# Retention, latent attention and product-key expert layer over prompt and sample tiles

A Trainium2 kernel in raw Bass, and a series of changes to it. Each change is traced through the code, then its result is given.

The kernel runs one layer over five tiles of 128 rows, four of prompt and one of eight decode sequences of sixteen rows. PE, ACT and DVE each walk the same list `STEPS` for every tile: retention, latent attention, output projection, and the product-key search that picks 128 experts per row. After each step an engine runs some units: in tile 0 these are the remaining input projections, and later they are the expert picks of the previous tile, two picks per unit, accumulated in `acc` from rows that Pool gathers into eight slots of `rows`. SP loads weights, projections and the decode caches, and stores results. The engines are ordered only by explicit semaphores, and the scratch tensor `work` is laid out anew for each stage.

## The inputs

The reference program's inputs, by name, type and shape:

~~~text
x_prompt: float32 [1, 512, 1024]
x_sample: float32 [8, 16, 1024]
cache_mla_ckv: float32 [1, 8, 256, 256]
cache_mla_krope: float32 [1, 8, 256, 32]
state_retention: float32 [1, 8, 8, 64, 64]
ln1_w: float32 [1, 1024]
w_in: float32 [1, 1024, 2592]
ret_gn_w: float32 [1, 512]
mla_q_norm_w: float32 [1, 256]
mla_w_uq: float32 [1, 256, 8, 96]
mla_kv_norm_w: float32 [1, 256]
mla_w_uk: float32 [1, 256, 8, 64]
mla_w_uv: float32 [1, 256, 8, 64]
w_o: float32 [1, 1024, 1024]
ln2_w: float32 [1, 1024]
peer_w_q: float32 [1, 1024, 2048]
peer_sub_keys: float32 [1, 8, 2, 128, 128]
peer_u: float32 [1, 16384, 1024]
peer_v: float32 [1, 16384, 1024]
lnf_w: float32 [1024]
~~~

## The kernel

This version passes the check below. Parts that the changes do not touch are left out, as marked.

~~~python
from contextlib import ExitStack
import numpy as np
import concourse.bass as bass
from concourse import mybir
F32 = mybir.dt.float32
U32 = mybir.dt.uint32
ALU = mybir.AluOpType
ACT = mybir.ActivationFunctionType
AX_X = mybir.AxisListType.X
P = 128
D_MODEL = 1024
SEQ = 512
DEC_BATCH = 8
DEC_SEQ = 16
PAST = 256
CHUNK = 64
EPS = 1e-6
HEADS = 8
HD = 64
ROPE = 32
RANK = 256
QD = HD + ROPE
IN_COLS = 4 * HEADS * HD + 2 * RANK + ROPE
PROMPT_TILES = SEQ // P
TILES = PROMPT_TILES + 1
SAMPLE = PROMPT_TILES
KD = D_MODEL // P
KEYS = 128
TOPK = 16
EXPERTS = KEYS * KEYS
HP = 2 * HEADS
PICKS = HEADS * TOPK
SLOTS = 8
ROUNDS = PICKS // SLOTS
GROUP = 2
GROUPS = SLOTS // GROUP
SCALE = float(QD) ** -0.5
OFF_Q, OFF_K, OFF_V, OFF_G = 0, 512, 1024, 1536
OFF_CQ, OFF_CKV, OFF_KPE = 2048, 2304, 2560
MASKED = -1e30
LOWEST = -3.0e38
STEPS = ([("rotate", 0, 1), ("turn_qk", 0, 1), ("ret_scores", 0, 1), ("ret_sums", 0, 2), ("ret_norm", 0, 1),
          ("silu", 0, 1), ("stats", 0, 1), ("latents", 0, 1), ("turn_c", 0, 2), ("q_rope", 0, 1),
          ("q_nope", 0, 1), ("q_lat", 0, 1), ("q_lat", 1, 1)]
         + [("attend", i, 1) for i in range(HEADS + 3)]
         + [("values_up", 0, 2), ("turn_mix", 0, 2)]
         + [("w_o", i, 1) for i in range(4)]
         + [("residual", 0, 1), ("norm2", 0, 1), ("turn_x2", 0, 2)]
         + [("query", i, 1) for i in range(HEADS + 2)]
         + [("pairs", 0, 1)] + [("best", i, 1) for i in range(4)]
         + [("places", 0, 1), ("picks", 0, 1), ("picks", 1, 1), ("gates", 0, 1)])
UNITS = PICKS // GROUP
LAST_UNITS = UNITS - sum(n for _, _, n in STEPS)
assert LAST_UNITS >= 0
def log_decay():
    return np.log1p(-np.exp2(-5.0 - np.arange(HEADS)))
def tables():
    pos = np.concatenate([np.arange(SEQ), PAST + np.tile(np.arange(DEC_SEQ), DEC_BATCH)]).astype(np.float32)
    def angles(half):
        inv = (np.float32(10000.0) ** (-np.arange(half, dtype=np.float32) / half)).astype(np.float32)
        a = (pos[:, None] * inv[None, :]).astype(np.float32).astype(np.float64)
        lay = lambda m: np.ascontiguousarray(m.astype(np.float32).reshape(TILES, P, half).transpose(1, 0, 2))
        return lay(np.cos(a)), lay(np.sin(a))
    lg = log_decay()
    k_scale = HD ** -0.5
    i = np.arange(P)
    gap = np.abs(i[:, None] - i[None, :])
    seen = (i[:, None] // CHUNK) <= (i[None, :] // CHUNK)
    same = (i[:, None] // DEC_SEQ) == (i[None, :] // DEC_SEQ)
    decay = np.exp(lg[None, :, None] * gap[:, None, :]) * k_scale
    d_prompt = decay * seen[:, None, :]
    d_sample = decay * same[:, None, :]
    s = i % DEC_SEQ
    own = (i[:, None] // DEC_SEQ == np.arange(DEC_BATCH)[None, :]).astype(np.float64)
    q_prompt = np.exp(lg[None, :] * (i[:, None] + 1.0))
    q_sample = np.exp(lg[None, :] * (s[:, None] + 1.0))[:, :, None] * own[:, None, :]
    k_prompt = np.exp(lg[None, :] * (P - 1.0 - i[:, None])) * k_scale
    k_sample = np.exp(lg[None, :] * (DEC_SEQ - 1.0 - s[:, None])) * k_scale
    cos64, sin64 = angles(HD // 2)
    cos32, sin32 = angles(ROPE // 2)
    out = dict(cos64=cos64, sin64=sin64, cos32=cos32, sin32=sin32, d_prompt=d_prompt, d_sample=d_sample,
               q_prompt=q_prompt, q_sample=q_sample, k_prompt=k_prompt, k_sample=k_sample, own=own,
               s_decay=np.tile(np.exp(lg * P)[None, :], (HD, 1)), ident=np.eye(P),
               count16=np.tile(np.arange(TOPK)[None, :], (P, 1)))
    return {k: np.ascontiguousarray(v.astype(np.float32)) for k, v in out.items()}
def build(nc, a, out):
    g_sample = [float(np.exp(v * DEC_SEQ)) for v in log_decay()]
    ctx = ExitStack()
    with ctx:
        def sb(name, shape, dt=F32):
            return ctx.enter_context(nc.sbuf_tensor(name, shape, dt))
        def sem(name):
            return ctx.enter_context(nc.semaphore(name))
        proj_d = nc.dram_tensor("proj_d", (TILES, P, IN_COLS), F32, kind="Internal").ap()
        rows = sb("rows", [P, SLOTS, 2 * D_MODEL])
        WB = 3
        wblk = sb("wblk", [P, WB, D_MODEL])
        PJ, MIX, R = 0, 3104, 4128
# ... lines 99 to 108 left out
        q_prompt = sb("q_prompt", [P, HEADS])
        q_sample = sb("q_sample", [P, HEADS, DEC_BATCH])
        k_prompt = sb("k_prompt", [P, HEADS])
        k_sample = sb("k_sample", [P, HEADS])
        own = sb("own", [P, DEC_BATCH])
        s_decay = sb("s_decay", [HD, HEADS])
        count16 = sb("count16", [P, TOPK])
# ... lines 116 to 125 left out
        krt = keys_all[0:ROPE, 2048:2560]
        st_in = [keys_all[0:HD, 512 * i:512 * i + 512].rearrange("p (b e) -> p b e", b=DEC_BATCH) for i in range(2)]
        st_out = [keys_all[0:HD, 1024 + 512 * i:1536 + 512 * i].rearrange("p (b e) -> p b e", b=DEC_BATCH)
                  for i in range(2)]
        state = sb("state", [HD, HEADS, HD])
# ... lines 131 to 135 left out
        DR = 4
# ... lines 137 to 143 left out
        def wv(lo, n, parts=P, dt=None):
            return work[0:parts, lo:lo + n]
        def three(ap, k):
            return ap.rearrange("p (k n) -> p k n", k=k)
        flat_rows = rows[:, :, :].rearrange("p s n -> p (s n)")
        xt = three(flat_rows[:, 0:TILES * D_MODEL], KD)
# ... lines 150 to 162 left out
        osq = wv(R + 6144, 512)
        vmask = [three(wv(R + 6656 + 512 * i, 512), DEC_BATCH) for i in range(2)]
        ost = [three(wv(R + 7680, 512), DEC_BATCH)] * 2
        sgm = wv(R + 8192, 512)
        cqn = wv(R, 256)
# ... lines 168 to 178 left out
        qlat = wv(R + 3776, 2048).rearrange("p (k h n) -> p k h n", k=2, h=HEADS)
        qlat_s = wv(R + 3776, 2048).rearrange("p (k b m) -> p k b m", k=2, b=DEC_BATCH)
        prob_t = [wv(R + 5824 + 512 * i, 512) for i in range(2)]
        olat = wv(R + 6848, 2048).rearrange("p (k h n) -> p k h n", k=2, h=HEADS)
        mix_t = three(wv(R + 1728, 1024), KD)
        ca_t = [three(wv(PJ + 1536 * i, 512), 2) for i in range(2)]
        ca = [three(wv(PJ + 1536 * i + 512, 512), 2) for i in range(2)]
        ca_r = [wv(PJ + 1536 * i + 1024, 256, ROPE) for i in range(2)]
        ca_n = [wv(PJ + 1536 * i + 1280, 256, DEC_SEQ) for i in range(2)]
        x2_t = three(wv(R, 1024), KD)
        pq_t = three(wv(R + 1024, 2048), HP)
# ... lines 190 to 195 left out
        tif = three(wv(MIX + 512, 256), HP)
        bv = three(wv(MIX + 768, 128), HEADS)
        bj = three(wv(MIX + 896, 128).bitcast(U32), HEADS)
        sm = [wv(R + 128 * i, 128) for i in range(8)]
        F = [ctx.enter_context(nc.psum_tensor(f"F{i}", [P, 512], F32)) for i in range(4)]
        acc = ctx.enter_context(nc.psum_tensor("acc", [P, D_MODEL], F32))
        xps = ctx.enter_context(nc.psum_tensor("xps", [P, D_MODEL], F32))
        def f4(i, parts=P):
            return F[i][0:parts, :].rearrange("p (k n) -> p k n", k=4)
        def f8(i, parts=P):
            return F[i][0:parts, :].rearrange("p (k n) -> p k n", k=8)
        xt_in, xs_in, consts_in, small_in = (sem("xt0_in"), sem("xt_in")), sem("xs_in"), sem("consts_in"), sem("small_in")
        win_in = [sem(f"win_in{i}") for i in range(2)]
        stored = [sem(f"stored{i}") for i in range(4)]
        pj_in, xres_in, wblk_in = sem("pj_in"), sem("xres_in"), [sem(f"wblk_in{i}") for i in range(WB)]
        dmask_in = sem("dmask_in")
        st_landed = [sem(f"st_landed{i}") for i in range(2)]
        st_stored = [sem(f"st_stored{i}") for i in range(2)]
        keys_in = [sem(f"keys_in{i}") for i in range(2)]
        values_in = [sem(f"values_in{i}") for i in range(2)]
        outs_done = sem("outs_done")
        new_ckv_out = sem("new_ckv_out")
        y_out = sem("y_out")
        sq_done, ms1, root1, rstd1_ok = sem("sq_done"), sem("ms1"), sem("root1"), sem("rstd1_ok")
        xt_ok, mm_in, ev_in = sem("xt_ok"), sem("mm_in"), sem("ev_in")
        dve_step, act_step = sem("dve_step"), sem("act_step")
        qk_ok, tr_qk, ev_qk = sem("qk_ok"), sem("tr_qk"), sem("ev_qk")
        mm_s, ev_s, mm_oi, mm_os, mm_up = sem("mm_s"), sem("ev_s"), sem("mm_oi"), sem("mm_os"), sem("mm_up")
        mm_ss, ev_ss, mm_su, ev_su, vm_ok = sem("mm_ss"), sem("ev_ss"), sem("mm_su"), sem("ev_su"), sem("vm_ok")
        kd_ok, state_ok = sem("kd_ok"), sem("state_ok")
        ms_gn, root_gn, eg_ok = sem("ms_gn"), sem("root_gn"), sem("eg_ok")
        y_ok = sem("y_ok")
        ms_c, root_c, c_ok, kpe_ok = sem("ms_c"), sem("root_c"), sem("c_ok"), sem("kpe_ok")
        tr_c, ev_c, mm_pe, qpe_ok = sem("tr_c"), sem("ev_c"), sem("mm_pe"), sem("qpe_ok")
        mm_qn, ev_qn, tr_pe, ev_pe, mm_ql, ev_ql = (sem("mm_qn"), sem("ev_qn"), sem("tr_pe"), sem("ev_pe"),
                                                    sem("mm_ql"), sem("ev_ql"))
        mm_sc, nm_ok, exp_ok, p_ok = sem("mm_sc"), sem("nm_ok"), sem("exp_ok"), sem("p_ok")
        tr_p, ev_pt, mm_pv, ev_pv = sem("tr_p"), sem("ev_pt"), sem("mm_pv"), sem("ev_pv")
        mm_mo, ev_mo, tr_mix, ev_mix, mm_wo, h_ok = (sem("mm_mo"), sem("ev_mo"), sem("tr_mix"), sem("ev_mix"),
                                                     sem("mm_wo"), sem("h_ok"))
        wblk_used = sem("wblk_used")
        ms_2, root_2, x2_ok, tr_x2, ev_x2 = sem("ms_2"), sem("root_2"), sem("x2_ok"), sem("tr_x2"), sem("ev_x2")
        ev_pq, mm_ps, ev_ps = sem("ev_pq"), sem("mm_ps"), sem("ev_ps")
        bd_ok, be_ok, picks_ok = sem("bd_ok"), sem("be_ok"), sem("picks_ok")
        idx_here, rows_free = sem("idx_here"), sem("rows_free")
        rows_in = [sem(f"rows_in{i}") for i in range(SLOTS)]
        xps_ok, dot_ok, gel_ok, wgt_ok, diag_ok = (sem("xps_ok"), sem("dot_ok"), sem("gel_ok"), sem("wgt_ok"),
                                                   sem("diag_ok"))
        sq_f, ms_f, root_f, y_done = sem("sq_f"), sem("ms_f"), sem("root_f"), sem("y_done")
        items = [(cb, 0) for cb in range(6)] + [(cb, t) for cb in range(6) for t in range(1, TILES)]
        NIN = len(items)
        banks = [acc[:, 0:512], acc[:, 512:1024], xps[:, 0:512], xps[:, 512:1024]]
        width = [512] * 5 + [ROPE]
        N_SMALL = 7
        stores = [16 * len(range(6 + (i - 6) % 4, NIN, 4)) for i in range(4)]
        def nkeys(t):
            return P * (t + 1) if t < SAMPLE else PAST + DEC_SEQ
        def pieces(t):
            return [(P * j, min(P, nkeys(t) - P * j)) for j in range((nkeys(t) + P - 1) // P)]
        block = ctx.enter_context(nc.Block())
        @block.sync
        def _(sp):
            sp.dma_start(xt[:, :, 0:P], a["x_t"][:, :, 0:P]).then_inc(xt_in[0], 16)
            sp.dma_start(ln1[:, :], a["ln1"]).then_inc(xt_in[0], 16)
            sp.dma_start(xs, a["x_all"].rearrange("(t p) d -> p t d", p=P)).then_inc(xs_in, 16)
            for dst, name in ((cos64, "cos64"), (sin64, "sin64"), (cos32, "cos32"), (sin32, "sin32"),
                              (q_sample, "q_sample"), (dmask, "d_prompt")):
                sp.dma_start(dst[:, :, :], a[name]).then_inc(consts_in, 16)
            for dst, name in ((q_prompt, "q_prompt"), (k_prompt, "k_prompt"), (k_sample, "k_sample"), (own, "own"),
                              (s_decay, "s_decay"), (count16, "count16"), (ident, "ident"), (gnw, "gn"),
# ... lines 266 to 272 left out
            def store_y(t):
                sp.wait_ge(y_done, t + 1)
                dst = out["y_prompt"][P * t:P * t + P, :] if t < SAMPLE else out["y_sample"]
                sp.dma_start(dst, hbuf[:, t % 2, :]).then_inc(y_out, 16)
            for t in range(TILES):
# ... lines 278 to 294 left out
                if t < SAMPLE:
                    sp.dma_start(out["ckv_p"][P * t:P * t + P, :], ckv[:, t, :]).then_inc(outs_done, 16)
                else:
                    sp.dma_start(out["ckv_s"], ckvn_s).then_inc(new_ckv_out, 16)
                sp.wait_ge(kpe_ok, t + 1)
                dst = out["kr_p"][P * t:P * t + P, :] if t < SAMPLE else out["kr_s"]
                sp.dma_start(dst, kpe).then_inc(outs_done, 16)
                if t >= 2:
                    store_y(t - 2)
                    sp.wait_ge(y_out, 16 * (t - 1))
                sp.dma_start(hbuf[:, t % 2, :], a["x_all"][P * t:P * t + P, :]).then_inc(xres_in, 16)
                if 1 <= t < SAMPLE:
                    sp.dma_start(pj, proj_d[t + 1]).then_inc(pj_in, 16)
                if t == SAMPLE - 1:
                    sp.wait_ge(ev_s, 2 * SAMPLE)
                    sp.dma_start(dmask[:, :, :], a["d_sample"]).then_inc(dmask_in, 16)
                if t == SAMPLE:
                    sp.wait_ge(new_ckv_out, 16)
                    for b in range(DEC_BATCH + 2):
                        if b < DEC_BATCH:
                            if b >= 2:
                                sp.wait_ge(mm_sc, SAMPLE * HEADS + b - 1)
                            s = keys_in[b % 2]
                            sp.dma_start(ca_t[b % 2], a["cache_t"][b]).then_inc(s, 16)
                            sp.dma_start(ca_r[b % 2], a["cache_rt"][b]).then_inc(s, 16)
                        if b >= 2:
                            c = b - 2
                            if c >= 2:
                                sp.wait_ge(mm_pv, SAMPLE * HEADS + c - 1)
                            s = values_in[c % 2]
                            sp.dma_start(ca[c % 2], a["cache"][c].rearrange("(k p) c -> p k c", p=P)
                                         ).then_inc(s, 16)
                            sp.dma_start(ca_n[c % 2], out["ckv_s"][DEC_SEQ * c:DEC_SEQ * c + DEC_SEQ, :]
                                         ).then_inc(s, 16)
                for i in range(KD + HP):
                    n = t * (KD + HP) + i
                    if n >= WB:
                        sp.wait_ge(wblk_used, n - WB + 1)
                    src = a["w_o"][P * i:P * i + P, :] if i < KD else a["w_q"][i - KD]
                    sp.dma_start(wblk[:, n % WB, :], src).then_inc(wblk_in[n % WB], 16)
                if t == 0:
                    for i in range(4):
                        sp.wait_ge(stored[i], stores[i])
                    sp.dma_start(pj, proj_d[1]).then_inc(pj_in, 16)
            store_y(SAMPLE - 1)
            store_y(SAMPLE)
            sp.wait_ge(y_out, 16 * TILES)
            sp.wait_ge(outs_done, 16 * (1 + SAMPLE + TILES))
            for i in range(2):
                sp.wait_ge(st_stored[i], 16 * HEADS // 2)
        @block.gpsimd
        def _(pool):
            for n in range(12):
# ... lines 348 to 350 left out
                pool.dma_start(win[n % 2][:, :, 0:width[cb]],
                               a["w_in"][:, 512 * cb:512 * cb + width[cb]].rearrange("(k p) n -> p k n", p=P)
                               ).then_inc(win_in[n % 2], 16)
            pool.wait_ge(mm_in, NIN)
            for i in range(4):
                pool.wait_ge(stored[i], stores[i])
            for t in range(TILES):
                pool.wait_ge(picks_ok, t + 1)
                with pool.Fori(0, ROUNDS // 2) as r2:
                    for half in range(2):
# ... lines 361 to 373 left out
        def _(pe):
# ... lines 375 to 391 left out
            def turn_qk(t):
                pe.wait_ge(qk_ok, t + 1)
                for g in range(4):
                    dst = f4(g, HD)
                    for i in range(4):
                        last = tr(dst[:, i, :], qk[:, HD * (4 * g + i):HD * (4 * g + i + 1)], ident[:, :])
                    last.then_inc(tr_qk, 1)
            def ret_scores(t):
                pe.wait_ge(ev_qk, 4 * (t + 1))
                for g in range(2):
                    for i in range(4):
                        h = 4 * g + i
                        last = mm(f4(g)[:, i, :], k_t[:, h, :], q_t[:, h, :], start=True, stop=True)
                    last.then_inc(mm_s, 1)
# ... lines 406 to 437 left out
            def turn_c(t):
                kv_new = ckv[:, t, :] if t < SAMPLE else ckvn_s
                pe.wait_ge(c_ok, t + 1)
                pe.wait_ge(kpe_ok, t + 1)
                for k in range(2):
                    tr(f4(2)[:, k, :], cqn[:, P * k:P * k + P], ident[:, :])
                    tr(f4(2)[:, 2 + k, :], kv_new[:, P * k:P * k + P], ident[:, :])
                tr(F[3][0:ROPE, 0:P], kpe, ident[:, :]).then_inc(tr_c, 1)
            def q_rope(t):
                pe.wait_ge(ev_c, t + 1)
                for k in range(2):
                    last = mm(F[0][:, 0:256], cq_t[:, k, :], w4[:, k, :, HD:QD], start=(k == 0), stop=(k == 1))
                last.then_inc(mm_pe, 1)
            def q_nope(t):
                for g in range(2):
                    for i in range(4):
                        for k in range(2):
                            last = mm(f4(1 + g, HD)[:, i, :], w4[:, k, 4 * g + i, 0:HD], cq_t[:, k, :],
                                      start=(k == 0), stop=(k == 1))
                    last.then_inc(mm_qn, 1)
# ... lines 458 to 470 left out
                    for i in range(4):
                        h = 4 * g + i
                        last = mm(f4(bank)[:, i, :], w_ukt[:, h, P * k:P * k + P], qn_t[:, h, :],
                                  start=True, stop=True)
                    last.then_inc(mm_ql, 1)
            def scores(t, u):
                n = t * HEADS + u
                if u == 0:
                    pe.wait_ge(ev_ql, 4 * (t + 1))
                if u >= 2:
                    pe.wait_ge(exp_ok, n - 1)
                nk = nkeys(t)
                dst = F[u % 2]
                if t < SAMPLE:
                    for k in range(2):
                        mm(dst[:, 0:nk], qlat[:, k, u, :], ckvt[:, k, 0:nk], start=(k == 0), stop=False)
                    last = mm(dst[:, 0:nk], qpe_t[:, u, :], krt[:, 0:nk], start=False, stop=True)
                else:
                    pe.wait_ge(keys_in[u % 2], 32 * (u // 2 + 1))
                    cut = slice(DEC_SEQ * u, DEC_SEQ * u + DEC_SEQ)
                    for k in range(2):
                        mm(dst[:, 0:PAST], qlat_s[:, k, u, :], ca_t[u % 2][:, k, :], start=(k == 0), stop=False)
                    mm(dst[:, 0:PAST], qpe_t[:, u, :], ca_r[u % 2], start=False, stop=True)
                    for k in range(2):
                        mm(dst[:, PAST:nk], qlat_s[:, k, u, :], ckvt_s[:, k, cut], start=(k == 0), stop=False)
                    last = mm(dst[:, PAST:nk], qpe_t[:, u, :], krt_s[:, cut], start=False, stop=True)
                last.then_inc(mm_sc, 1)
            def turn_probs(t, u):
                n = t * HEADS + u
                pe.wait_ge(p_ok, n + 1)
                if u >= 1:
                    pe.wait_ge(ev_pt, n)
                for j, (lo, w) in enumerate(pieces(t)):
                    last = tr(F[2][0:w, P * j:P * j + P], prob[u % 2][:, lo:lo + w], ident[:, :])
                last.then_inc(tr_p, 1)
            def values(t, u):
                n = t * HEADS + u
                pe.wait_ge(ev_pt, n + 1)
                if t == SAMPLE:
                    pe.wait_ge(values_in[u % 2], 32 * (u // 2 + 1))
                if u >= 1:
                    pe.wait_ge(ev_pv, n)
                for k in range(2):
                    for j, (lo, w) in enumerate(pieces(t)):
                        if t < SAMPLE:
                            lhs = ckv[:, j, P * k:P * k + P]
                        else:
                            lhs = ca[u % 2][:, j, P * k:P * k + P] if j < 2 else ca_n[u % 2][:, P * k:P * k + P]
                        last = mm(F[3][:, P * k:P * k + P], lhs, prob_t[u % 2][0:w, P * j:P * j + P],
                                  start=(j == 0), stop=(j == len(pieces(t)) - 1))
                last.then_inc(mm_pv, 1)
            def values_up(t):
                pe.wait_ge(ev_pv, HEADS * (t + 1))
                for h in range(HEADS):
                    for k in range(2):
                        last = mm(f8(0)[:, h, :], olat[:, k, h, :], w_uv[:, k, HD * h:HD * h + HD],
                                  start=(k == 0), stop=(k == 1))
                last.then_inc(mm_mo, 1)
            def turn_mix(t):
                pe.wait_ge(y_ok, t + 1)
                for g in range(2):
                    if g == 1:
                        pe.wait_ge(ev_mo, t + 1)
                    for i in range(4):
                        k = 4 * g + i
                        last = tr(f4(1 + g)[:, i, :], mix[:, P * k:P * k + P], ident[:, :])
                    last.then_inc(tr_mix, 1)
# ... lines 538 to 547 left out
            def turn_x2(t):
                pe.wait_ge(x2_ok, t + 1)
                for g in range(2):
                    for i in range(4):
                        k = 4 * g + i
                        last = tr(f4(1 + g)[:, i, :], xn2[:, t % 2, P * k:P * k + P], ident[:, :])
                    last.then_inc(tr_x2, 1)
# ... lines 555 to 568 left out
            def key_scores(t, g):
                pe.wait_ge(ev_pq, 4 * t + g + 1)
                if g >= 2:
                    pe.wait_ge(ev_ps, 4 * t + g - 1)
                for i in range(4):
                    hp = 4 * g + i
                    last = mm(f4(1 + g % 2)[:, i, :], pq_t[:, hp, :], subk[:, hp, :], start=True, stop=True)
                last.then_inc(mm_ps, 1)
            def first_sum(t):
                if t >= 1:
                    pe.wait_ge(y_done, t)
                else:
                    pe.wait_ge(ev_in, NIN)
                for c in range(2):
                    mm(acc[:, 512 * c:512 * c + 512], ident[:, :], hbuf[:, t % 2, 512 * c:512 * c + 512],
                       start=True, stop=False, skip_group_check=True)
            def add_pick(j, s):
                pe.wait_ge(diag_ok, j * SLOTS + s + 1)
                for c in range(2):
                    last = mm(acc[:, 512 * c:512 * c + 512], diag[:, s % DR, :],
                              rows[:, s, D_MODEL + 512 * c:D_MODEL + 512 * c + 512],
                              start=False, stop=False, skip_group_check=True)
                last.then_inc(rows_free, 1)
            def unit(t, n):
                if t == 0:
                    if 6 + n < NIN:
                        project_in(6 + n)
                    return
                if n == 0:
                    first_sum(t - 1)
                for i in range(GROUP):
                    pick = n * GROUP + i
                    add_pick((t - 1) * ROUNDS + pick // SLOTS, pick % SLOTS)
            pe.sem_inc(rows_free, SLOTS)
            for t in range(TILES):
                n = 0
                for step, i, units in STEPS:
                    if step == "turn_qk":
                        turn_qk(t)
# ... lines 608 to 617 left out
                    elif step == "q_lat":
                        q_lat(t, i)
                    elif step == "attend":
                        if i < HEADS:
                            scores(t, i)
                        if i >= 3:
                            values(t, i - 3)
                        if 2 <= i < HEADS + 2:
                            turn_probs(t, i - 2)
                    elif step == "values_up":
                        values_up(t)
                    elif step == "turn_mix":
                        turn_mix(t)
                    elif step == "w_o":
                        w_o(t, i)
                    elif step == "turn_x2":
                        turn_x2(t)
                    elif step == "query":
                        if i < HEADS:
                            query(t, i)
                        if i >= 2 and i % 2 == 0:
                            key_scores(t, i // 2 - 1)
                    for _ in range(units):
                        unit(t, n)
                        n += 1
# ... lines 643 to 650 left out
        def _(act):
# ... lines 652 to 674 left out
            def turn_qk(t):
                for g in range(4):
                    act.wait_ge(tr_qk, 4 * t + g + 1)
                    dst = (q_t, q_t, k_t, k_t)[g][:, 4 * (g % 2):4 * (g % 2) + 4, :]
                    copy(dst, f4(g, HD)).then_inc(ev_qk, 1)
                nc.scalar.activation(sgm, pj[:, OFF_G:OFF_G + 512], ACT.Exp, scale=-1.0).then_inc(eg_ok, 1)
            def spread_copy(t, dst, g, src):
                if t < SAMPLE:
                    return copy(dst[:, 4 * g:4 * g + 4, :], src)
                by_seq = dst.rearrange("p b (h s) -> p b h s", h=HEADS)[:, :, 4 * g:4 * g + 4, :]
                return copy(by_seq, src.rearrange("p h (b s) -> p b h s", b=DEC_BATCH))
            def turn_c(t):
                act.wait_ge(tr_c, t + 1)
                copy(cq_t, f4(2)[:, 0:2, :])
                kt, rt = (ckvt[:, :, P * t:P * t + P], krt[:, P * t:P * t + P]) if t < SAMPLE else (ckvt_s, krt_s)
                copy(kt, f4(2)[:, 2:4, :])
                copy(rt, F[3][0:ROPE, 0:P]).then_inc(ev_c, 1)
            def q_nope(t):
                for g in range(2):
                    act.wait_ge(mm_qn, 2 * t + g + 1)
                    copy(qn_t[:, 4 * g:4 * g + 4, :], f4(1 + g, HD)).then_inc(ev_qn, 1)
# ... lines 696 to 713 left out
            def copy_probs(t, u):
                n = t * HEADS + u
                act.wait_ge(tr_p, n + 1)
                if u >= 2:
                    act.wait_ge(mm_pv, n - 1)
                full = [q for q in pieces(t) if q[1] == P]
                last = copy(prob_t[u % 2][:, 0:P * len(full)], F[2][:, 0:P * len(full)])
                if t == SAMPLE:
                    last = copy(prob_t[u % 2][0:DEC_SEQ, PAST:PAST + P], F[2][0:DEC_SEQ, PAST:PAST + P])
                last.then_inc(ev_pt, 1)
            def copy_values(t, u):
                act.wait_ge(mm_pv, t * HEADS + u + 1)
                src = F[3][:, 0:256].rearrange("p (k n) -> p k n", k=2)
                if t < SAMPLE:
                    copy(olat[:, :, u, :], src).then_inc(ev_pv, 1)
                else:
                    for k in range(2):
                        last = copy(olat[:, k, :, DEC_SEQ * u:DEC_SEQ * u + DEC_SEQ],
                                    src[:, k, :].rearrange("p (h s) -> p h s", h=HEADS))
                    last.then_inc(ev_pv, 1)
            def values_up(t):
                act.wait_ge(mm_mo, t + 1)
                copy(mix[:, 512:1024], F[0][:, :]).then_inc(ev_mo, 1)
            def turn_mix(t):
                for g in range(2):
                    act.wait_ge(tr_mix, 2 * t + g + 1)
                    copy(mix_t[:, 4 * g:4 * g + 4, :], f4(1 + g)).then_inc(ev_mix, 1)
            def turn_x2(t):
                for g in range(2):
                    act.wait_ge(tr_x2, 2 * t + g + 1)
                    copy(x2_t[:, 4 * g:4 * g + 4, :], f4(1 + g)).then_inc(ev_x2, 1)
            def copy_queries(t, g):
                act.wait_ge(wblk_used, t * (KD + HP) + KD + 4 * g + 4)
                copy(pq_t[:, 4 * g:4 * g + 4, :], f4(3 if g % 2 == 0 else 0)).then_inc(ev_pq, 1)
            def copy_key_scores(t, g):
                act.wait_ge(mm_ps, 4 * t + g + 1)
                copy(sc[:, 4 * g:4 * g + 4, :], f4(1 + g % 2)).then_inc(ev_ps, 1)
            def weights(t, j, g, gate_at):
# ... lines 752 to 754 left out
                act.wait_ge(gel_ok, j * GROUPS + g + 1)
                act.wait_ge(picks_ok, t + 1)
                for i in range(GROUP):
                    s = GROUP * g + i
# ... lines 759 to 766 left out
            def finish(t):
                act.wait_ge(rows_free, SLOTS + PICKS * (t + 1))
                act.wait_ge(dot_ok, GROUPS * ROUNDS * (t + 1))
                nc.scalar.activation(xps[:, :], acc[:, :], ACT.Square, accum_out=stat[:, 36:37]).then_inc(sq_f, 1)
                act.wait_ge(ms_f, t + 1)
                nc.scalar.activation(stat[:, 38:39], stat[:, 37:38], ACT.Sqrt).then_inc(root_f, 1)
            def unit(t, n):
                if t == 0:
                    if 6 + n < NIN:
                        project_in(6 + n)
                    return
                r, g = divmod(n, GROUPS)
                weights(t - 1, (t - 1) * ROUNDS + r, g,
# ... lines 780 to 782 left out
            for t in range(TILES):
                n = 0
                for step, i, units in STEPS:
                    if step == "turn_qk":
                        turn_qk(t)
# ... lines 788 to 797 left out
                    elif step == "q_lat":
                        q_lat(t, i)
                    elif step == "attend":
                        if 1 <= i <= HEADS:
                            exps(t, i - 1)
                        if i >= 3:
                            copy_values(t, i - 3)
                        if 2 <= i < HEADS + 2:
                            copy_probs(t, i - 2)
                    elif step == "values_up":
                        values_up(t)
                    elif step == "turn_mix":
                        turn_mix(t)
                    elif step == "norm2":
                        act.wait_ge(ms_2, t + 1)
# ... lines 813 to 820 left out
                    elif step == "picks" and i == 0:
                        act.wait_ge(bd_ok, t + 1)
                        nc.scalar.activation(sm[1], sm[0], ACT.Exp).then_inc(be_ok, 1)
                    for _ in range(units):
                        unit(t, n)
                        n += 1
# ... lines 827 to 835 left out
        def _(dve):
            v = nc.vector
            steps = [0]
            def link(ins):
                steps[0] += 1
                ins.then_inc(dve_step, 1)
                dve.wait_ge(dve_step, steps[0])
            def row(ap, n):
                return ap.unsqueeze(2).to_broadcast([ap.shape[0], ap.shape[1], n])
            def mid(ap, n):
                return ap.unsqueeze(1).to_broadcast([ap.shape[0], n, ap.shape[1]])
            def rotate(dst, src, tmp, cos, sin, heads, half):
                s = src.rearrange("p (h c d) -> p h c d", h=heads, c=2)
                d = dst.rearrange("p (h c d) -> p h c d", h=heads, c=2)
                m = tmp.rearrange("p (h c d) -> p h c d", h=heads, c=2)
                c, sn = mid(cos, heads), mid(sin, heads)
                v.tensor_tensor(d[:, :, 0, :], s[:, :, 0, :], c, ALU.mult)
                v.tensor_tensor(m[:, :, 0, :], s[:, :, 1, :], sn, ALU.mult)
                v.tensor_tensor(d[:, :, 1, :], s[:, :, 1, :], c, ALU.mult)
                link(v.tensor_tensor(m[:, :, 1, :], s[:, :, 0, :], sn, ALU.mult))
                v.tensor_tensor(d[:, :, 0, :], d[:, :, 0, :], m[:, :, 0, :], ALU.subtract)
                return v.tensor_tensor(d[:, :, 1, :], d[:, :, 1, :], m[:, :, 1, :], ALU.add)
            for part, (lo, hi) in enumerate(((0, P), (P, TILES * P))):
                dve.wait_ge(xt_in[part], 16 * (2 - part))
                for k in range(KD):
                    v.tensor_scalar(xt[:, k, lo:hi], xt[:, k, lo:hi], ln1[:, k:k + 1], None, ALU.mult
                                    ).then_inc(xt_ok, 1)
            dve.wait_ge(sq_done, TILES)
            v.tensor_scalar(ssq1[:, :], ssq1[:, :], 1.0 / D_MODEL, EPS, ALU.mult, ALU.add).then_inc(ms1, 1)
            dve.wait_ge(root1, 1)
            v.reciprocal(rstd1[:, :], rstd1[:, :]).then_inc(rstd1_ok, 1)
            dve.wait_ge(consts_in, 16 * 18)
            o3 = three(ret_o, HEADS)
            def rotate_qk(t):
                if t == 0:
                    dve.wait_ge(ev_in, 6)
                else:
                    dve.wait_ge(picks_ok, t)
                    dve.wait_ge(pj_in, 16 * t)
                rotate(qk, pj[:, 0:1024], rtmp, cos64[:, t, :], sin64[:, t, :], 2 * HEADS, HD // 2
                       ).then_inc(qk_ok, 1)
                dve.wait_ge(qk_ok, t + 1)
                kd = k_sample if t == SAMPLE else k_prompt
                v.tensor_tensor(three(kdec, HEADS), three(qk[:, 512:1024], HEADS), row(kd[:, :], HD), ALU.mult
                                ).then_inc(kd_ok, 1)
            def ret_scores(t):
                if t == SAMPLE:
                    dve.wait_ge(dmask_in, 16)
                for g in range(2):
                    dve.wait_ge(mm_s, 2 * t + g + 1)
                    v.tensor_tensor(s_td[g], f4(g), dmask[:, 4 * g:4 * g + 4, :], ALU.mult).then_inc(ev_s, 1)
            def sample_states(t):
                vv = three(pj[:, OFF_V:OFF_V + 512], HEADS)
                for h in range(HEADS):
                    if h >= 2:
                        dve.wait_ge(mm_su, h - 1)
                    v.tensor_tensor(vmask[h % 2], mid(vv[:, h, :], DEC_BATCH), row(own[:, :], HD), ALU.mult
                                    ).then_inc(vm_ok, 1)
                    dve.wait_ge(mm_ss, h + 1)
# ... lines 895 to 956 left out
            def maxima(t, u):
                n = t * HEADS + u
                nk = nkeys(t)
                dve.wait_ge(mm_sc, n + 1)
                if t < SAMPLE:
                    link(v.memset(F[u % 2][0:CHUNK, nk - CHUNK:nk], MASKED))
# ... lines 963 to 967 left out
            def normalise(t, u):
                n = t * HEADS + u
                nk = nkeys(t)
                dve.wait_ge(exp_ok, n + 1)
                link(v.reciprocal(stat[:, 28 + u % 2:29 + u % 2], stat[:, 26 + u % 2:27 + u % 2]))
                v.tensor_scalar(prob[u % 2][:, 0:nk], prob[u % 2][:, 0:nk], stat[:, 28 + u % 2:29 + u % 2], None,
                                ALU.mult).then_inc(p_ok, 1)
# ... lines 975 to 983 left out
            def norm2(t):
                dve.wait_ge(root_2, t + 1)
                link(v.reciprocal(stat[:, 31:32], stat[:, 31:32]))
                v.scalar_tensor_tensor(xn2[:, t % 2, :], hbuf[:, t % 2, :], stat[:, 31:32], ln2[:, :],
                                       ALU.mult, ALU.mult).then_inc(x2_ok, 1)
# ... lines 989 to 1007 left out
            def pairs():
                v.tensor_copy(tif, ti)
                link(v.tensor_tensor(cand, tv4[:, :, 0, :].unsqueeze(3).to_broadcast(wide),
                                     tv4[:, :, 1, :].unsqueeze(2).to_broadcast(wide), ALU.add))
# ... lines 1012 to 1020 left out
            def look_up(c):
                link(v.tensor_tensor(hot3, row(sm[4 + c], TOPK), mid(count16[:, :], PICKS), ALU.is_equal))
                link(v.tensor_tensor(hot, hot, tif4[:, :, c, :].unsqueeze(2).to_broadcast(wide), ALU.mult))
                link(v.tensor_reduce(sm[6 + c], hot3, AX_X, ALU.add))
            def gates(t):
                v.scalar_tensor_tensor(eidx[:, t % 2, :], sm[6], float(KEYS), sm[7], ALU.mult, ALU.add)
                dve.wait_ge(be_ok, t + 1)
                link(v.tensor_reduce(stat[:, 48:56], three(sm[1], HEADS), AX_X, ALU.add))
                link(v.reciprocal(stat[:, 48:56], stat[:, 48:56]))
                v.tensor_tensor(three(gate[:, t % 2, :], HEADS), three(sm[1], HEADS), row(stat[:, 48:56], TOPK),
                                ALU.mult).then_inc(picks_ok, 1)
            def first_dot(t):
                if t >= 1:
                    dve.wait_ge(sq_f, t)
                else:
                    dve.wait_ge(ev_in, NIN)
                v.tensor_copy(xps[:, :], xn2[:, t % 2, :]).then_inc(xps_ok, 1)
                dve.wait_ge(xps_ok, t + 1)
            def dot(j, s):
                dve.wait_ge(rows_in[s], j * 16 + 16)
                last = v.tensor_tensor_reduce(rows[:, s, 0:D_MODEL], rows[:, s, 0:D_MODEL], xps[:, :],
                                              1.0, 0.0, ALU.mult, ALU.add, dots[:, s:s + 1])
                if s % GROUP == GROUP - 1:
                    last.then_inc(dot_ok, 1)
            def finish(t):
                dve.wait_ge(sq_f, t + 1)
                v.tensor_scalar(stat[:, 37:38], stat[:, 36:37], 1.0 / D_MODEL, EPS, ALU.mult, ALU.add
                                ).then_inc(ms_f, 1)
                dve.wait_ge(root_f, t + 1)
                link(v.reciprocal(stat[:, 39:40], stat[:, 38:39]))
                v.scalar_tensor_tensor(hbuf[:, t % 2, :], acc[:, :], stat[:, 39:40], lnf[:, :],
                                       ALU.mult, ALU.mult).then_inc(y_done, 1)
            def unit(t, n):
                if t == 0:
                    return
                if n == 0:
                    first_dot(t - 1)
# ... lines 1058 to 1062 left out
            for t in range(TILES):
                n = 0
                for step, i, units in STEPS:
                    if step == "rotate":
                        rotate_qk(t)
# ... lines 1068 to 1079 left out
                    elif step == "q_rope":
                        dve.wait_ge(mm_pe, t + 1)
                        rotate(qpe, F[0][:, 0:256], ptmp, cos32[:, t, :], sin32[:, t, :], HEADS, ROPE // 2
                               ).then_inc(qpe_ok, 1)
                    elif step == "attend":
                        if 2 <= i < HEADS + 2:
                            normalise(t, i - 2)
# ... lines 1087 to 1103 left out
                    elif step == "gates":
                        gates(t)
                    for _ in range(units):
                        unit(t, n)
                        n += 1
# ... lines 1109 to 1116 left out
def kernel(**inputs):
# ... lines 1118 to 1122 left out
    def spread(w):
        return con(np.broadcast_to(w.reshape(1, -1), (P, w.size)))
    x_all = np.concatenate([x["x_prompt"][0], x["x_sample"].reshape(P, D_MODEL)], axis=0)
    cache = x["cache_mla_ckv"][0]
    arrays.update(
        x_all=x_all,
# ... lines 1129 to 1139 left out
        uv=np.concatenate([x["peer_u"][0], x["peer_v"][0]], axis=1),
        cache=con(cache),
        cache_t=con(cache.transpose(0, 2, 1).reshape(DEC_BATCH, 2, P, PAST).transpose(0, 2, 1, 3)),
        cache_rt=con(x["cache_mla_krope"][0].transpose(0, 2, 1)),
        state=con(x["state_retention"][0]),
    )
    outputs = dict(y_prompt=(SEQ, D_MODEL), y_sample=(P, D_MODEL), ckv_p=(SEQ, RANK), kr_p=(SEQ, ROPE),
                   state_p=(HD, HEADS, HD), ckv_s=(P, RANK), kr_s=(P, ROPE),
                   state_s=(DEC_BATCH, HEADS, HD, HD))
    nc = _bacc.Bacc("TRN2", target_bir_lowering=False, num_devices=1)
    ins = {k: nc.dram_tensor(f"in_{k}", v.shape, F32, kind="ExternalInput").ap() for k, v in arrays.items()}
    outs = {k: nc.dram_tensor(f"out_{k}", s, F32, kind="ExternalOutput").ap() for k, s in outputs.items()}
# ... lines 1152 to 1163 left out
~~~

## The check

Each version is built for the chip and then run in the instruction-level simulator with its race detector on. The run must end, and the outputs must be finite and agree with the reference within bounds. A version can fail by a data race (a PSUM bank conflict among them), a semaphore race, a deadlock, NaN or inf, wrong values, a read of memory that it has not written, or a refusal by the build. The simulator fills memory that was never written with NaN and refuses most reads of bytes that still belong to an earlier tile.

## Change 1, to the kernel above

~~~diff
--- before.py
+++ after.py
@@ -506,8 +506,6 @@
             def values(t, u):
                 n = t * HEADS + u
                 pe.wait_ge(ev_pt, n + 1)
-                if t == SAMPLE:
-                    pe.wait_ge(values_in[u % 2], 32 * (u // 2 + 1))
                 if u >= 1:
                     pe.wait_ge(ev_pv, n)
                 for k in range(2):
~~~

The change removes the wait on `values_in` that PE made in `values` for the sample tile. Two things are to be checked: whether the `mm_pv` wait still keeps each reload of `ca` and `ca_n` behind the matmuls that read them, and whether the waits left on PE ensure that the transfers into `ca[u % 2]` and `ca_n[u % 2]` have landed before `values` reads them.

For `c >= 2`, SP loads `ca[c % 2]` and `ca_n[c % 2]` after `sp.wait_ge(mm_pv, SAMPLE * HEADS + c - 1)`. The prompt tiles raise `mm_pv` to 32, so this count is the last matmul of `values(t, c - 2)`, the previous reader of those buffers. Each reload stays behind its readers.

In `values`, PE now waits on `ev_pt` and `ev_pv`, both raised by ACT copies. PE's DMA wait in this stage is `keys_in` in `scores`. Step `i` runs `scores(t, i)` and then `values(t, i - 3)`, and SP issues keys `c + 3` after values `c`. The Trainium skill's DMA page says that a completion increment lands only after every earlier write from that SDMA engine, and 128-partition loads use all 16. For `c` from 0 to 4, the keys wait therefore covers the values load.

At step 8, `if i < HEADS` skips `scores`. SP's pass `b = 7` issues the last keys first and the values of `c = 5` after them, so no keys increment follows that load. `values(t, 5)` reads `ca[1]` unordered against the transfer writing it, which is a data race.

Verdict: it fails with a data race.

Result: the version failed with a data race.

~~~text
RaceCondition: Single-core race (core 0)
READ(work) without proper synchronization with prior op WRITE(work) that updates values_in1 to 80, but this READ only waited on values_in1 >= 64. The prior op is SDMA packets on HWDGE queue of SP (qSPDynamicHW) engines 0,1,2,3,4,5,6,7,8,9,10,11,12,13,14,15 (#188 on engine 0).
Prior Instruction I-381 :  SP DMACopy wait:S[mm_pv]>=36 out=[dt.float32@work_set+2048:[[13344, 128], [256, 2], [1, 256]]] in=[dt.float32@in_cache_set+327680:[[256, 128], [32768, 2], [1, 256]]] queue=qSPDynamicHW mode=Copy oob_is_err=True cce_op=AluOpType.bypass single_packet=False ant_dge_precooked=True  update:S[values_in1]+=16
[cut]
~~~

## Change 2, to the kernel above

~~~diff
--- before.py
+++ after.py
@@ -42,8 +42,8 @@
 STEPS = ([("rotate", 0, 1), ("turn_qk", 0, 1), ("ret_scores", 0, 1), ("ret_sums", 0, 2), ("ret_norm", 0, 1),
           ("silu", 0, 1), ("stats", 0, 1), ("latents", 0, 1), ("turn_c", 0, 2), ("q_rope", 0, 1),
           ("q_nope", 0, 1), ("q_lat", 0, 1), ("q_lat", 1, 1)]
-         + [("attend", i, 1) for i in range(HEADS + 3)]
-         + [("values_up", 0, 2), ("turn_mix", 0, 2)]
+         + [("attend", i, 1 + (i % 3 != 2)) for i in range(HEADS + 3)]
+         + [("values_up", 0, 2), ("turn_mix", 0, 1)]
          + [("w_o", i, 1) for i in range(4)]
          + [("residual", 0, 1), ("norm2", 0, 1), ("turn_x2", 0, 2)]
          + [("query", i, 1) for i in range(HEADS + 2)]
~~~

The change gives two units instead of one to eight of the eleven `attend` steps in `STEPS`, and one instead of two to `turn_mix`. Two things are to be checked: whether the units still total at most `UNITS`, with every pick run before `finish`, and whether the moved `project_in` and pick units leave every engine's waits satisfiable by instructions not queued behind them.

The units in `STEPS` are 15 up to the second `q_lat`, then 8 × 2 + 3 = 19 in `attend`, 3 in `values_up` and `turn_mix`, 4 in `w_o`, 4 up to `turn_x2`, 10 in `query` and 9 from `pairs` to `gates`. They total 64, equal to `UNITS`, so `LAST_UNITS` is 0 and the assertion holds. Units 0 to 63 run 128 picks, and `add_pick` raises `rows_free` once for each, which supplies the `PICKS` per tile that `finish` awaits beyond the initial `SLOTS`.

PE, ACT and DVE walk the same list, running the step and then `unit(t, n)` with `n` rising. Units move alike on all three and keep their mutual order. In tile 0 the last nine projections fall in `attend` 0 to 4.

A pick unit awaits `rows_in`, `gel_ok` and `diag_ok` counts of its own pick or group; its gather awaits the previous tile's `picks_ok` and slots freed by earlier units. `attend` awaits `exp_ok`, `p_ok` and `ev_pt` from its own or earlier steps. Units use `acc` and `xps` in PSUM, while `attend` uses `F`, and every step already ran at least one unit before the change. Taking each step and then its units satisfies these waits in turn.

Verdict: it passes the check.

Result: the version passed the check.

## Change 3, to the kernel above

~~~diff
--- before.py
+++ after.py
@@ -211,8 +211,7 @@
         dmask_in = sem("dmask_in")
         st_landed = [sem(f"st_landed{i}") for i in range(2)]
         st_stored = [sem(f"st_stored{i}") for i in range(2)]
-        keys_in = [sem(f"keys_in{i}") for i in range(2)]
-        values_in = [sem(f"values_in{i}") for i in range(2)]
+        cache_in = [sem(f"cache_in{i}") for i in range(2)]
         outs_done = sem("outs_done")
         new_ckv_out = sem("new_ckv_out")
         y_out = sem("y_out")
@@ -310,22 +309,15 @@
                     sp.dma_start(dmask[:, :, :], a["d_sample"]).then_inc(dmask_in, 16)
                 if t == SAMPLE:
                     sp.wait_ge(new_ckv_out, 16)
-                    for b in range(DEC_BATCH + 2):
-                        if b < DEC_BATCH:
-                            if b >= 2:
-                                sp.wait_ge(mm_sc, SAMPLE * HEADS + b - 1)
-                            s = keys_in[b % 2]
-                            sp.dma_start(ca_t[b % 2], a["cache_t"][b]).then_inc(s, 16)
-                            sp.dma_start(ca_r[b % 2], a["cache_rt"][b]).then_inc(s, 16)
+                    for b in range(DEC_BATCH):
                         if b >= 2:
-                            c = b - 2
-                            if c >= 2:
-                                sp.wait_ge(mm_pv, SAMPLE * HEADS + c - 1)
-                            s = values_in[c % 2]
-                            sp.dma_start(ca[c % 2], a["cache"][c].rearrange("(k p) c -> p k c", p=P)
-                                         ).then_inc(s, 16)
-                            sp.dma_start(ca_n[c % 2], out["ckv_s"][DEC_SEQ * c:DEC_SEQ * c + DEC_SEQ, :]
-                                         ).then_inc(s, 16)
+                            sp.wait_ge(mm_pv, SAMPLE * HEADS + b - 1)
+                        s = cache_in[b % 2]
+                        sp.dma_start(ca_t[b % 2], a["cache_t"][b]).then_inc(s, 16)
+                        sp.dma_start(ca_r[b % 2], a["cache_rt"][b]).then_inc(s, 16)
+                        sp.dma_start(ca[b % 2], a["cache"][b].rearrange("(k p) c -> p k c", p=P)).then_inc(s, 16)
+                        sp.dma_start(ca_n[b % 2], out["ckv_s"][DEC_SEQ * b:DEC_SEQ * b + DEC_SEQ, :]
+                                     ).then_inc(s, 16)
                 for i in range(KD + HP):
                     n = t * (KD + HP) + i
                     if n >= WB:
@@ -486,7 +478,7 @@
                         mm(dst[:, 0:nk], qlat[:, k, u, :], ckvt[:, k, 0:nk], start=(k == 0), stop=False)
                     last = mm(dst[:, 0:nk], qpe_t[:, u, :], krt[:, 0:nk], start=False, stop=True)
                 else:
-                    pe.wait_ge(keys_in[u % 2], 32 * (u // 2 + 1))
+                    pe.wait_ge(cache_in[u % 2], 64 * (u // 2 + 1))
                     cut = slice(DEC_SEQ * u, DEC_SEQ * u + DEC_SEQ)
                     for k in range(2):
                         mm(dst[:, 0:PAST], qlat_s[:, k, u, :], ca_t[u % 2][:, k, :], start=(k == 0), stop=False)
@@ -506,8 +498,6 @@
             def values(t, u):
                 n = t * HEADS + u
                 pe.wait_ge(ev_pt, n + 1)
-                if t == SAMPLE:
-                    pe.wait_ge(values_in[u % 2], 32 * (u // 2 + 1))
                 if u >= 1:
                     pe.wait_ge(ev_pv, n)
                 for k in range(2):
~~~

The change replaces `keys_in` and `values_in` with one pair, `cache_in`, and loads all four cache buffers of a sequence together after one `mm_pv` wait. Two things are to be checked: whether each load that `scores` awaits depends only on `values` calls that PE issues before that `scores`, and whether the `cache_in` count awaited in `scores` also covers the `ca` and `ca_n` that `values` reads.

On SP, every pass with `b >= 2` begins with `sp.wait_ge(mm_pv, SAMPLE * HEADS + b - 1)`. The four prompt tiles leave `mm_pv` at 32, so pass 2 needs 33, which is the last matmul of `values(t, 0)` of the sample tile. PE's `attend` step `i` issues `scores(t, i)` and then `values(t, i - 3)`, so `values(t, 0)` comes in step 3, behind `scores(t, 2)` and `scores(t, 3)`.

`scores(t, 2)` awaits `cache_in[0]` at 64 * (2 // 2 + 1) = 128. Pass 0 contributes four loads of 16, which is 64, and the other 64 come from pass 2. The circle closes: PE stands at `scores(t, 2)`, `values(t, 0)` is queued behind it, `mm_pv` stays at 32, SP stands before the loads of pass 2, and `cache_in[0]` stays at 64.

The count itself covers the value buffers: 64 per sequence includes `ca` and `ca_n`, and `values(t, u)` follows `scores(t, u)` on PE. That coverage does not help, because from sequence 2 on the awaited load depends on work queued behind the wait. The kernel deadlocks.

Verdict: it deadlocks.

Result: the version deadlocked.

~~~text
DeadlockException: Deadlock detected!
simulate(): machine quiescent with 47 timeline(s) still parked — deadlock:
  core 0 I-1037: parked on SemWait { wait: SyncWait { sync_type: semaphore, id: 195, ant_name: Some("rows_free"), wait_mode: sem_ge_reg, wait_value: None, wait_reg: Some("Pool_tmp_1034") }, receive_overhead_ns: 8 }
  core 0 I-11998: parked on SemWait { wait: SyncWait { sync_type: semaphore, id: 168, ant_name: Some("mm_sc"), wait_mode: sem_ge_imm, wait_value: Some(35), wait_reg: None }, receive_overhead_ns: 7 }
  core 0 I-12000: parked on DeviceAcquire { device: Engine { engine: DVE, component: WAIT_STAGE }, role: OTHER, parts: DeviceParts { mask: 65535, mode: 0 } }
  core 0 I-12625: parked on DeviceAcquire { device: Engine { engine: Activation, component: WAIT_STAGE }, role: OTHER, parts: DeviceParts { mask: 65535, mode: 0 } }
[cut]
~~~
